# A change to a kernel

A Trainium2 kernel in raw Bass. Each change is traced through the code before it is run; then its result is given, and at the end why.

## The inputs

From the reference program:

~~~python
D_MODEL = 1024
BATCH = 1
SEQ = 512
DEPTH = 1
POOL_WIDTH = D_MODEL // 2
POOL_WINDOWS = (2, 4, 8, 16)
N_POOL_GROUPS = len(POOL_WINDOWS)
POOL_GROUP = POOL_WIDTH // N_POOL_GROUPS
N_HEADS = 8
HEAD_DIM = 64
ATTN_WIDTH = N_HEADS * HEAD_DIM
MOBA_BLOCK = 256
MOBA_TOPK = 3
Q_CHUNK = 32
D_FF = 4 * D_MODEL
N_BRANCHES = 2
IN_WIDTH = POOL_WIDTH + 3 * ATTN_WIDTH + N_BRANCHES * D_MODEL
EPS = 1e-6
NEG = -1e30
CHUNK = 64
D_CONV = D_MODEL
CONV_WIDTH = 31
SSM_EXPAND = 2
D_INNER = SSM_EXPAND * D_MODEL
N_SSM_HEADS = D_INNER // HEAD_DIM
D_STATE = 128
N_GROUPS = 4
SSM_CONV_WIDTH = 4
D_XBC = D_INNER + 2 * N_GROUPS * D_STATE
D_FF_2 = ((8 * D_MODEL // 3 + 255) // 256) * 256
IN_COLS = 2 * D_CONV + D_INNER + D_XBC + N_SSM_HEADS + 2 * D_MODEL
NORM_EPS = 1e-6
LN_EPS = 1e-5
_drawn_inputs = setup_inputs
def setup_inputs(seed=0):
    out = dict(first_inputs(seed))
    for name, value in second_inputs(seed + 1).items():
        if name != "x":
            out[name + "_2"] = value
    return out
def setup_inputs(seed=0):
    import zlib
    import numpy as np
    out = dict(_drawn_inputs(seed))
    spreads = {}
    factors = {'norm_mix_pre': 2.92,
     'b_gate': 8.0,
     'pool_scale': 3.743,
     'norm_mix_post': 3.606,
     'norm_mlp_pre': 4.129,
     'norm_mlp_post': 12.375,
     'b_ada_mix_2': 8.0,
     'norm_mix_w_2': 3.515,
     'conv_dw_b_2': 42.42,
     'conv_ln_w_2': 24.13,
     'conv_ln_b_2': 200.0,
     'ssm_conv_b_2': 59.146,
     'd_skip_2': 200.0,
     'ssm_norm_w_2': 18.254,
     'b_ada_ffn_2': 24.077,
     'norm_ffn_w_2': 8.0}
    for name, (base, spread) in spreads.items():
        noise = np.random.default_rng([zlib.crc32(name.encode()), seed]).standard_normal(out[name].shape)
        drawn = base * np.exp(spread * noise) if base else spread * noise
        out[name] = __import__('jax').numpy.asarray(drawn.astype(out[name].dtype))
    for name, factor in factors.items():
        out[name] = (out[name] * factor).astype(out[name].dtype)
    return out
~~~

## The kernel

This version passes the check below. Parts that the changes do not touch are left out, as marked.

~~~python
from contextlib import ExitStack
import numpy as np
import concourse.bass as bass
from concourse import mybir
F32 = mybir.dt.float32
F32R = mybir.dt.float32r
ACT = mybir.ActivationFunctionType
ALU = mybir.AluOpType
AX = mybir.AxisListType
P = 128
S = 512
D = 1024
KC = D // P
# ... lines 14 to 77 left out
def build(nc, x_in, w_in, cols_in, poolw_in, ada_in, c_in, out):
# ... lines 79 to 84 left out
    with ExitStack() as ctx:
# ... lines 86 to 172 left out
        sq = sb("sq", [P, 2, S])
# ... lines 174 to 179 left out
        sq_sum = dist[:, :]
        y_sq = [sq[:, 0, :], sq[:, 1, :], tmp[:, 0, :], tmp[:, 1, :]]
# ... lines 182 to 249 left out
        ysq_ready = sem("ysq_ready")
        sq_sum_step = sem("sq_sum_step")
# ... lines 252 to 359 left out
        def _(sp):
# ... lines 361 to 369 left out
            with sp.Fori(1, P_END // 2) as i:
# ... lines 371 to 383 left out
        def _(pool):
# ... lines 385 to 406 left out
            def panels_of(at, until):
                with pool.Fori(at, until) as i:
# ... lines 409 to 437 left out
        def _(pe):
# ... lines 439 to 589 left out
                            hp = slice(HEAD * head, HEAD * head + HEAD)
                            mm = pe.matmul(aux[3][hp, j * P:S], v_n[:, j * P + HEAD * head:j * P + HEAD * head + HEAD],
                                           probs_t[head][:, j, j * P:S], start=(j == 0), stop=(j == QT - 1))
                    mm.then_inc(pv_done, 2)
                if first:
                    first_pair()
                    tile_high(0, 1, 2, 4, 8, wide(2), a_hi, a_lo, first=True)
                    first_sums()
                    tile_high(0, 1, 3, 4, 8, wide(3), a_hi, a_lo, of=slice(0, KC // 2))
                    spread(0)
                    tile_low(0, 1, 2, 4, wide(2), a_hi, first=True)
                    third(3, 1)
                    scores(0)
                    third(3, 2)
                    scores(1)
                    third(4, 0)
                    scores(2)
                    third(4, 1)
                    scores(3)
                    third(4, 2)
                    turn_v()
                else:
                    tile_pair([(i, 0, j, 4, 8, wide(j)) for j in range(2)], a_hi, a_lo,
                              (a_hi_ready, 1), (a_lo_ready, 1), False)
                    g(2)
                    scores(0)
                    for part in range(3):
                        third(3, part)
                        scores(part + 1)
                    turn_v()
                    g(4)
                turned_behind = ((), (), (0, 1), (2,), (3,), (4,), (5,), (6, 7), ()) if first else \
                    ((0,), (1,), (2,), (3,), (4,), (5,), (6,), (7,), ())
                for n in range(9):
                    third(5 + n // 3, n % 3)
                    for m in turned_behind[n]:
                        turn_probs(m)
                values()
            pair_of_heads(0, True)
            with pe.Fori(1, PAIRS) as i:
                pair_of_heads(i, False)
            def branch_tiles(panel, t, k0):
                blocks = [[(4 * k + m, k0 + k) for k in range(4)] for m in range(4)]
                tile_pair([(0, P_BRANCH + panel, t + m, 0, 0, blocks[m]) for m in range(2)], b_hi, b_lo,
                          (b_hi_ready, k0 + 1), (b_lo_ready, k0 + 2), False)
                for m in range(2, 4):
                    tile(0, P_BRANCH + panel, t + m, 0, 0, blocks[m], b_hi, b_lo)
            t = T_BRANCH
            for panel in range(2):
                branch_tiles(panel, t, 0)
                t += 4
            pe.wait_ge(poolw_loaded, 16)
            for g4 in range(4):
                pe.wait_ge(win_ready, g4 + 1)
                pe.matmul(aux[g4][:, :], poolw[:, g4, :], pool_x[:, g4, :], start=True, stop=True) \
                    .then_inc(einsum_done, 1)
            for panel in range(2, 4):
                branch_tiles(panel, t, 4)
                t += 4
            with pe.Fori(0, 2) as i:
                tile_pair([(i, P_WOUT, T_WOUT + j, 2, 4, wide(j)) for j in range(2)], a_hi, a_lo,
                          (a_hi_ready, KC + 1), (a_lo_ready, KC + 1), True)
                for j in range(2, 4):
                    tile(i, P_WOUT + j // 2, T_WOUT + j, 2, 4, wide(j), a_hi, a_lo, first=j % 2 == 0)
            def keep_busy(bank, count):
                for _ in range(count):
                    pe.transpose(aux[bank][:, P:2 * P], ident[:, :], ident[:, :])
            def sums_of_sum(steps, squares_made=None):
                pe.wait_ge(sq_sum_step, steps)
                parts = [sq_sum]
                if squares_made is not None:
                    pe.wait_ge(ysq_ready, squares_made)
                    parts.append(sq[:, 1, :])
                for n, of in enumerate(parts):
                    for j in range(QT):
                        mm = pe.matmul(aux[0][:, j:j + 1], of[:, j * P:(j + 1) * P], ones[:, 0:1],
                                       start=(n == 0 and j == 0), stop=(n == len(parts) - 1 and j == QT - 1),
                                       skip_group_check=True)
                mm.then_inc(sum_done, 1)
            def keep_products(bank, count):
# ... lines 670 to 678 stand in the diff
                               start=True, stop=True)
            mm.then_inc(r_second, 1)
            def first_four():
                def product(j, k, weights, operand, start=False, stop=False):
                    w = slice((2 * k + j % 2) * P, (2 * k + j % 2 + 1) * P)
                    return pe.matmul(gemm_bank[(T_MLP + j) % 4][:, :], weights[(P_MLP + j // 2) % 2][:, w], operand[:, k, :],
                                     start=start, stop=stop)
                for n, k in enumerate(NEW_ORDER):
                    pe.wait_ge(a_hi_ready, 2 * KC + n + 1)
                    for j in range(4):
                        if n == 0:
                            pe.wait_ge(w_hi_ready, P_MLP + j // 2 + 1)
                            pe.wait_ge(bank_free[(T_MLP + j) % 4], (T_MLP + j) // 4 + 1)
                        product(j, k, whi, a_hi, start=(n == 0))
                        if j < 2:
                            if n == 0:
                                pe.wait_ge(w_lo_ready, P_MLP + 1)
                            product(j, k, wlo, a_hi)
                for n, k in enumerate(NEW_ORDER):
                    pe.wait_ge(a_lo_ready, 2 * KC + n + 1)
                    for j in range(2):
                        mm = product(j, k, whi, a_lo, stop=(n == KC - 1))
                        if n == KC - 1:
                            mm.then_inc(tile_done, 1)
                for k in NEW_ORDER:
                    product(2, k, whi, a_lo)
                for k in NEW_ORDER[:KC // 2]:
                    product(3, k, whi, a_lo)
                pe.wait_ge(sq_total, 6)
                for j in range(QT):
                    mm = pe.matmul(aux[0][:, j:j + 1], sq_acc[:, j * P:(j + 1) * P], ones[:, 0:1],
                                   start=(j == 0), stop=(j == QT - 1), skip_group_check=True)
                mm.then_inc(sum_done, 1)
                for k in NEW_ORDER[KC // 2:]:
                    product(3, k, whi, a_lo)
                tile_low(0, P_MLP + 1, T_MLP + 2, 8, wide(2), a_hi, first=True)
                spread(2)
                tile_low(0, P_MLP + 1, T_MLP + 3, 8, wide(3), a_hi)
            def mlp(i, first):
                if first:
                    first_four()
                else:
                    tile_pair([(i, P_MLP, T_MLP + j, 8, 16, wide(j)) for j in range(2)], a_hi, a_lo,
                              (a_hi_ready, 2 * KC + 1), (a_lo_ready, 2 * KC + 1), True)
                    for j in range(2, 4):
                        tile(i, P_MLP + 1, T_MLP + j, 8, 16, wide(j), a_hi, a_lo, first=j % 2 == 0)
                for j in range(4, 8):
                    tile(i, P_MLP + j // 2, T_MLP + j, 8, 16, wide(j), a_hi, a_lo, first=j % 2 == 0)
                tile_pair([(i, P_MLP + 4, T_MLP + 8 + j, 8, 16, wide(j)) for j in range(2)], b_hi, b_lo,
                          (b_hi_ready, KC + KC * i + 1), (b_lo_ready, 1 + KC + KC * i + 1), False)
                for j in range(2, 8):
                    tile(i, P_MLP + 4 + j // 2, T_MLP + 8 + j, 8, 16, wide(j), b_hi, b_lo, first=j % 2 == 0)
            def sums_of_parts():
                pe.wait_ge(sq_sum_step, 17)
                pe.wait_ge(gained_step, KC - 2)
                pe.wait_ge(cross_step, 2 * (KC - 2) + 1)
                for n, of in ((0, sq_sum), (1, gained_sum), (2, cross_sum)):
                    for j in range(QT):
                        mm = pe.matmul(aux[0][:, 3 * j + n:3 * j + n + 1], of[:, j * P:(j + 1) * P], ones[:, 0:1],
                                       start=(n == 0 and j == 0), stop=False, skip_group_check=True)
                mm.then_inc(early_sums, 1)
            def sums_of_last():
                pe.wait_ge(cross_step, 2 * (KC - 2) + 2)
                for j in range(QT):
                    pe.matmul(aux[0][:, 3 * j + 2:3 * j + 3], cross[:, j * P:(j + 1) * P], ones[:, 0:1],
                              start=False, stop=False, skip_group_check=True)
                pe.wait_ge(ysq_ready, 16)
                for j in range(QT):
                    mm = pe.matmul(aux[0][:, 3 * j:3 * j + 2], sq[:, 1, j * P:(j + 1) * P], one_gain2[:, :],
                                   start=False, stop=(j == QT - 1), skip_group_check=True)
                mm.then_inc(sum_done, 2)
            mlp(0, True)
            with pe.Fori(1, MLP_GROUPS) as i:
                mlp(i, False)
            sums_of_parts()
            sums_of_last()
            keep_busy(1, 3)
            spread(3)
            keep_busy(2, 5)
            pe.wait_ge(rinv_ready, 5)
# ... lines 759 to 893 left out
            with pe.Fori(1, GROUPS) as i:
# ... lines 895 to 976 left out
            def first_ffn_pair():
                slot = P_FFN % 2
                for k in range(KC):
# ... lines 980 to 989 left out
                    if k == 4:
                        pe.wait_ge(ffn_squares, 1)
                        for j in range(QT):
                            mm = pe.matmul(aux[0][:, j:j + 1], sq_sum[:, j * P:(j + 1) * P], ones[:, 0:1],
# ... lines 994 to 1018 left out
            for grp in range(FFN_GROUPS):
# ... lines 1020 to 1025 left out
                with pe.Fori(1 if grp == 0 else 0, FC // 2) as i:
# ... lines 1027 to 1032 left out
                if grp < FFN_GROUPS - 1:
                    with pe.Fori(0, 2) as i:
# ... lines 1035 to 1052 left out
            def last_sums(of, tiles, stop):
                for j in tiles:
                    mm = pe.matmul(aux[0][:, j:j + 1], of[:, j * P:(j + 1) * P], ones[:, 0:1],
                                   start=(of is sq_sum and j == 0), stop=(stop and j == tiles[-1]), skip_group_check=True)
# ... lines 1057 to 1069 left out
            pe.wait_ge(sq_sum_step, 33)
            last_sums(sq_sum, (0, 1, 2, 3), False)
# ... lines 1072 to 1074 left out
            pe.wait_ge(ysq_ready, 32)
            last_sums(sq[:, 1, :], (0, 1), True).then_inc(sum_done, 1)
# ... lines 1077 to 1083 left out
            pe.wait_ge(ysq_ready, 33)
            last_sums(sq[:, 1, :], (2, 3), True).then_inc(sum_done, 1)
# ... lines 1086 to 1088 left out
        def _(act):
# ... lines 1090 to 1125 left out
            with act.Fori(0, PAIRS) as i:
# ... lines 1127 to 1175 left out
            for i in range(2):
                for j in range(4):
                    act.wait_ge(tile_done, T_WOUT + 4 * i + j + 1)
                    act.wait_ge(sq_sum_step, 4 * i + max(j, 1))
                    act.activation(sq[:, j % 2, :], gemm_bank[(T_WOUT + j) % 4][:, :], ACT.Square).then_inc(ysq_ready, 1)
# ... lines 1181 to 1203 left out
            def mlp(i, first, last):
# ... lines 1205 to 1219 left out
                for j in range(8):
# ... lines 1221 to 1224 left out
                    if last:
                        act.wait_ge(y_step, 8 * i + j + 1)
                        act.wait_ge(sq_sum_step, 10 + max(j - 1, 0))
                        act.activation(sq[:, j % 2, :], y[:, j, :], ACT.Square).then_inc(ysq_ready, 1)
# ... lines 1229 to 1236 left out
            with act.Fori(1, MLP_GROUPS - 1) as i:
# ... lines 1238 to 1268 left out
            def ssm_group(i, first, last):
# ... lines 1270 to 1296 left out
                def c4_start(n):
# ... lines 1298 to 1301 left out
                    act.activation(sq[:, n % 2, :], src, ACT.Identity, bias=gc(G_SSM_B + n),
                                   scale=gc(G_SSM_W + SSM_TAPS * n + SSM_TAPS - 1)).then_inc(c4_init, 1)
                def c4_end(n):
                    j = 4 + n
                    act.wait_ge(freed(j), free_value(T_GRP + j) + 4 * i)
                    if n < 4:
# ... lines 1308 to 1310 left out
                        act.activation(e_row[n % 2], sq[:, n % 2, :], ACT.Silu).then_inc(silu_ready, 1)
                        act.wait_ge(silu_ready, 6 * i + n + 1)
                        act.activation(chunk(y_ssm, 4 * i + n), e_row[n % 2], ACT.Copy).then_inc(xcopy, 1)
                    else:
                        act.activation([b_t, c_t][n - 4], sq[:, n % 2, :], ACT.Silu).then_inc(silu_ready, 1)
# ... lines 1316 to 1376 left out
            zbuf = [tmp[:, 0, :], tmp[:, 1, :], sq[:, 0, :], sq[:, 1, :]]
# ... lines 1378 to 1384 left out
            with act.Fori(1, GROUPS - 1) as i:
# ... lines 1386 to 1474 left out
            for k in range(KC):
                act.wait_ge(h_ready, 2 * KC + k + 1)
                act.wait_ge(sq_sum_step, 18 + max(k - 1, 0))
                act.activation(sq[:, k % 2, :], h[:, k, :], ACT.Square).then_inc(ysq_ready, 1)
# ... lines 1479 to 1509 left out
            for grp in range(FFN_GROUPS):
                ffn_up(grp, 0, 0, 0, 0, 0), ffn_up(grp, 0, 1, 0, 0, 0)
                with act.Fori(0, FC // 2 - 1) as i:
# ... lines 1513 to 1517 left out
                for k in range(KC if grp < FFN_GROUPS - 1 else KC - 1):
                    if grp == FFN_GROUPS - 1:
                        act.wait_ge(h_ready, 4 * KC + k + 1)
                        act.wait_ge(sq_sum_step, 26 + max(k - 1, 0))
                        act.activation(sq[:, k % 2, :], h[:, k, :], ACT.Square).then_inc(ysq_ready, 1)
                    if p0 + k + 2 < P_END:
                        round_weights(0, p0 + k + 2, 0, t0 + k + 1, 0)
            for n, half in enumerate(HALF):
                tiles = slice(2 * n, 2 * n + 2)
                act.wait_ge(h_ready, 5 * KC + n)
                if n == 0:
                    act.wait_ge(sq_sum_step, 32)
                act.activation(sq[:, 1, half], h[:, KC - 1, half], ACT.Square).then_inc(ysq_ready, 1)
# ... lines 1531 to 1534 left out
        def _(dve):
# ... lines 1536 to 1564 left out
            for b in range(4):
                dve.sem_inc(bank_free[b], 1)
            dve.sem_inc(b_lo_ready, 1)
# ... lines 1568 to 1589 left out
            dve.sem_inc(sq_ready, 2)
# ... lines 1591 to 1599 left out
            with dve.Fori(0, PAIRS) as i:
# ... lines 1601 to 1610 left out
                        n = P * (qt + 1)
                        for head in range(2):
                            u = 2 * qt + head
                            dve.wait_ge(s_done, 8 * i + u + 1)
                            dve.scalar_tensor_tensor(probs[head][:, qt, 0:n], dist[:, S - n:S],
                                                     slopes[:, bass.ds(2 * i + head, 1)],
                                                     aux[head][:, 0:n], ALU.mult, ALU.add).then_inc(s_read, 1)
                        for head in range(2):
                            u = 2 * qt + head
                            dve.wait_ge(s_read, 8 * i + u + 1)
                            dve.tensor_reduce(neg_max[:, u:u + 1], probs[head][:, qt, 0:n], AX.X, ALU.max, negate=True) \
                                .then_inc(max_ready, 1)
                    if qt == 3:
                        store(3, chunk(pool_x, i))
                    if qt >= 1:
                        n = P * qt
                        for head in range(2):
                            u = 2 * qt - 2 + head
                            dve.wait_ge(exp_ready, 8 * i + u + 1)
                            dve.reciprocal(row_inv[:, u:u + 1], row_sum[:, u:u + 1]).then_inc(inv_step, 1)
                        for head in range(2):
                            u = 2 * qt - 2 + head
                            dve.wait_ge(inv_step, 8 * i + u + 1)
                            dve.tensor_scalar(probs[head][:, qt - 1, 0:n], probs[head][:, qt - 1, 0:n], row_inv[:, u:u + 1],
                                              None, ALU.mult).then_inc(probs_ready, 1)
                store(4, chunk(gates, 4 * i))
                store(5, chunk(gates, 4 * i + 1))
                store(6, chunk(gates, 4 * i + 2))
                store(7, chunk(gates, 4 * i + 3))
                dve.wait_ge(b_hi_ready, i + 1)
                dve.tensor_tensor(chunk(b_lo, i), aux[3][:, :], chunk(b_hi, i).bitcast(F32), ALU.subtract) \
                    .then_inc(b_lo_ready, 1)
            steps = 0
            dve.wait_ge(bank_free[3], 1 + 2 * PAIRS)
            for g in range(4):
                src = pool_x[:, g, :]
                if g:
                    dve.wait_ge(win_ready, g)
                for lvl in range(g + 1):
                    d = 1 << lvl
                    dst = win[lvl % 2]
                    dve.tensor_copy(dst[:, 0:d], src[:, 0:d]).then_inc(win_step, 1)
                    dve.tensor_tensor(dst[:, d:S], src[:, d:S], src[:, 0:S - d], ALU.add).then_inc(win_step, 1)
                    steps += 2
                    dve.wait_ge(win_step, steps)
                    src = dst
                w = 2 << g
                head_w = win[(g + 1) % 2]
                dve.tensor_tensor(head_w[:, 0:w - 1], src[:, 0:w - 1], recip_count[:, 0:w - 1], ALU.mult) \
                    .then_inc(win_step, 1)
                steps += 1
                dve.wait_ge(win_step, steps)
                dve.tensor_tensor(pool_x[:, g, 0:w - 1], head_w[:, 0:w - 1], pool_x[:, g, 0:w - 1], ALU.subtract) \
                    .then_inc(win_step, 1)
                steps += 1
                dve.wait_ge(win_step, steps)
                dve.scalar_tensor_tensor(pool_x[:, g, w - 1:S], src[:, w - 1:S], 1.0 / w, pool_x[:, g, w - 1:S],
                                         ALU.mult, ALU.subtract).then_inc(win_ready, 1)
            def gated_attention(m):
                dve.wait_ge(gate_ready, 2 * m + 1)
                dve.wait_ge(bank_free[m % 4], free_value(T_BRANCH + m))
                dve.tensor_tensor(gates[:, 8 + m, :], gates[:, 8 + m, :], y_attn[:, m, :], ALU.mult).then_inc(m_step, 1)
            for m in range(KC - 1):
                gated_attention(m)
            for g in range(4):
                dve.wait_ge(b_hi_ready, 4 + g + 1)
                dve.scalar_tensor_tensor(b_lo[:, 4 + g, :], aux[g][:, :], col("pool_scale", g),
                                         b_hi[:, 4 + g, :].bitcast(F32), ALU.mult, ALU.subtract).then_inc(b_lo_ready, 1)
            gated_attention(KC - 1)
            dve.wait_ge(gate_ready, 2 * KC)
            for m in range(KC):
                bank = gemm_bank[m % 4][:, :]
                dve.wait_ge(tile_done, T_BRANCH + 8 + m + 1)
                dve.tensor_tensor(bank, gates[:, m, :], bank, ALU.mult).then_inc(m_step, 1)
                dve.wait_ge(m_step, KC + m + 1)
                dve.tensor_tensor(a_raw[:, m, :], gates[:, 8 + m, :], bank, ALU.add).then_inc(m_ready, 1)
                dve.wait_ge(m_ready, m + 1)
                dve.sem_inc(bank_free[m % 4], 1)
                for k in range(max(m - 1, 0), m if m < KC - 1 else KC):
                    dve.wait_ge(a_hi_ready, KC + k + 1)
# ... lines 1691 to 1701 stand in the diff
            dve.wait_ge(r_ready, 2)
            dve.wait_ge(a_lo_ready, 16)
            for n, k in enumerate(NEW_ORDER):
                bank = aux[2 + n % 2][:, :]
                if k not in pool_step:
                    dve.tensor_tensor(bank, y[:, k, :], aux[1][:, :], ALU.mult).then_inc(post_step, 1)
                    dve.wait_ge(post_step, n + 1)
                    step = bank
                else:
                    dve.wait_ge(pool_scaled, n - 4)
                    step = pool_step[k]
                dve.tensor_tensor(h[:, k, :], h[:, k, :], step, ALU.add).then_inc(h_ready, 1)
            dve.sem_inc(post_step, 3)
            for n, k in enumerate(NEW_ORDER):
                low_parts(2 * KC + n - k, "norm_mlp_pre", (k,))
            dve.wait_ge(sq_ready, 2 * KC)
            for n in range(2, KC - 1):
                if n > 2:
                    dve.wait_ge(sq_total, n - 2)
                dve.tensor_tensor(aux[3][:, :], aux[3][:, :], new_sq[n], ALU.add).then_inc(sq_total, 1)
            dve.wait_ge(pool_pair, 1)
            dve.wait_ge(sq_total, 5)
            dve.tensor_tensor(sq_acc, aux[3][:, :], new_sq[0], ALU.add).then_inc(sq_total, 1)
            root_row(2)
            def ada_product(i, n):
                w, m = ada_w[n % ADA_SLOTS], 3 * (n // 2)
                def whole_tile(at, m):
                    return dve.tensor_tensor_reduce(w[:, at:at + D], w[:, at:at + D], c_row, 1.0, 0.0, ALU.mult, ALU.add,
                                                    mod_part[:, m:m + 1])
                dve.wait_ge(ada_loaded[n % ADA_SLOTS], 16 * (ADA_PIECES // ADA_SLOTS * i + n // ADA_SLOTS + 1))
                if n == 0 and not (isinstance(i, int) and i == 0):
                    dve.wait_ge(mod_ready, i)
                if n % 2 == 0:
                    whole_tile(0, m)
                    dve.tensor_tensor_reduce(w[:, D:], w[:, D:], c_row[:, 0:S], 1.0, 0.0, ALU.mult, ALU.add,
                                             mod_half[:, :]).then_inc(ada_used, 1)
                else:
                    dve.wait_ge(ada_used, ADA_PIECES * i + n)
                    dve.tensor_tensor_reduce(w[:, 0:S], w[:, 0:S], c_row[:, S:D], 1.0, mod_half[:, :], ALU.mult, ALU.add,
                                             mod_part[:, m + 1:m + 2])
                    whole_tile(S, m + 2).then_inc(ada_used, 1)
            def add_mod(i):
                dve.wait_ge(ada_used, ADA_PIECES * i + ADA_PIECES)
                dve.tensor_tensor(mod[:, bass.ds(12 * i, 12)] if not isinstance(i, int) else mod[:, 12 * i:12 * i + 12],
                                  mod_part[:, :],
                                  cols[:, bass.ds(COLS["b_ada"] + 12 * i, 12)], ALU.add).then_inc(mod_ready, 1)
            def mlp(i, first, last):
                for j in range(8):
                    t = T_MLP + j
                    dve.wait_ge(tile_done, t + 16 * i + 1)
                    bank = gemm_bank[t % 4][:, :]
                    value = first_relu if first and j == 0 else bank
                    dve.scalar_tensor_tensor(value, bank, 0.0, r_row, ALU.max, ALU.mult).then_inc(relu_ready, 1)
                    if first and j == 0:
                        dve.wait_ge(relu_ready, 1)
                        dve.sem_inc(bank_free[t % 4], 1)
                    n = j - ADA_FIRST if first else j
                    if 0 <= n < ADA_PIECES - ADA_DOWN[not first]:
                        ada_product(i, n)
                    dve.wait_ge(act_step, 8 * i + j + 1)
                    dve.tensor_tensor(b_lo[:, j, :], value, b_hi[:, j, :].bitcast(F32), ALU.subtract) \
                        .then_inc(b_lo_ready, 1)
                    if not (first and j == 0):
                        dve.wait_ge(b_lo_ready, 1 + KC + KC * i + j + 1)
                        dve.sem_inc(bank_free[t % 4], 1)
                for j in range(8):
                    t = T_MLP + 8 + j
                    bank = gemm_bank[t % 4][:, :]
                    dve.wait_ge(tile_done, t + 16 * i + 1)
                    if first:
                        dve.tensor_copy(y[:, j, :], bank).then_inc(y_step, 1)
                    else:
                        dve.tensor_tensor(y[:, j, :], y[:, j, :], bank, ALU.add).then_inc(y_step, 1)
                    dve.wait_ge(y_step, 8 * i + j + 1)
                    dve.sem_inc(bank_free[t % 4], 1)
                    if j < ADA_DOWN[not first]:
                        ada_product(i, ADA_PIECES - ADA_DOWN[not first] + j)
                    if j == (7 if first else 6):
                        add_mod(i)
                    if last:
# ... lines 1782 to 1785 left out
                    if last and j < 7:
# ... lines 1787 to 1790 left out
                        dve.wait_ge(ysq_ready, 8 + j + 1)
                        dve.wait_ge(sq_sum_step, 10 + j)
                        dve.tensor_tensor(sq_sum if j == 6 else sq_part, sq_part, sq[:, j % 2, :], ALU.add) \
                            .then_inc(sq_sum_step, 1)
# ... lines 1795 to 1811 left out
            with dve.Fori(1, MLP_GROUPS - 1) as i:
                mlp(i, False, False)
            dve.memset(sq_part, 0.0).then_inc(sq_sum_step, 1)
# ... lines 1815 to 1881 left out
            def ssm_group(i, first, last):
# ... lines 1883 to 1910 left out
                for q in range(2):
# ... lines 1912 to 1916 left out
                    dve.sem_inc(freed(2 * q), 1)
# ... lines 1918 to 1925 left out
                def conv4(n):
                    j = 4 + n
                    acc = sq[:, n % 2, :]
# ... lines 1929 to 2013 left out
            def gated_outputs(i):
                for q in range(4):
# ... lines 2016 to 2018 left out
                    dve.tensor_tensor(yk, yk, [tmp[:, 0, :], tmp[:, 1, :], sq[:, 0, :], sq[:, 1, :]][q], ALU.mult) \
# ... lines 2020 to 2022 left out
            with dve.Fori(1, GROUPS - 1) as i:
# ... lines 2024 to 2097 left out
            def add_gated(k, t, part, n, done_count):
# ... lines 2099 to 2105 left out
                dve.sem_inc(bank_free[t % 4], 1)
            def add_square(k, first, n):
                dve.wait_ge(ysq_ready, n + k + 1)
                dve.wait_ge(sq_sum_step, first + k)
                dve.tensor_tensor(sq_sum, sq_sum, sq[:, k % 2, :], ALU.add).then_inc(sq_sum_step, 1)
            dve.memset(sq_sum, 0.0).then_inc(sq_sum_step, 1)
# ... lines 2112 to 2124 left out
            dve.wait_ge(ysq_ready, 24)
            dve.wait_ge(sq_sum_step, 25)
            dve.tensor_tensor(sq_sum, sq_sum, sq[:, 1, :], ALU.add).then_inc(ffn_squares, 1)
# ... lines 2128 to 2139 left out
            def first_ffn_up():
# ... lines 2141 to 2153 left out
                dve.sem_inc(bank_free[(T_FFN + 1) % 4], 1)
# ... lines 2155 to 2157 left out
            def ffn_up(grp, i, j, t_it, n_it):
# ... lines 2159 to 2167 left out
                dve.sem_inc(bank_free[(t + 1) % 4], 1)
# ... lines 2169 to 2172 left out
            for grp in range(FFN_GROUPS):
# ... lines 2174 to 2178 left out
                with dve.Fori(0, FC // 2 - 1) as i:
                    ffn_up(grp, i, 2, 4, 2), ffn_up(grp, i, 3, 4, 2)
                ffn_up(grp, 0, FC - 1, 0, 0)
                if grp == FFN_GROUPS - 1:
                    dve.memset(sq_sum, 0.0).then_inc(sq_sum_step, 1)
# ... lines 2184 to 2295 left out
~~~

## The check

Each version is built for the chip and then run in the instruction-level simulator with its race detector on. The run must end, and the outputs must be finite and agree with the reference within bounds. A version can fail by a data race, a semaphore race, a deadlock, NaN or inf, wrong values, a read of memory that it has not written, or a refusal by the build. The simulator fills memory that was never written with NaN and refuses most reads of bytes that still belong to an earlier tile.

## Change 1, to the kernel above

~~~diff
--- before.py
+++ after.py
@@ -670,9 +670,8 @@
                 for _ in range(count):
                     pe.matmul(aux[bank][:, :], whi[P_MLP % 2][:, 0:P], whi[P_MLP % 2][:, 0:S], start=True, stop=True)
             pe.wait_ge(w_hi_ready, P_MLP + 1)
-            keep_products(1, 6)
-            sums_of_sum(9)
-            keep_products(1, 3)
+            sums_of_sum(KC, KC)
+            keep_products(1, 4)
             spread(1)
             for j in range(QT):
                 mm = pe.matmul(aux[0][:, j * P:(j + 1) * P], rinv[:, j:j + 1].to_broadcast([P, P]), ident[:, :],
@@ -1691,11 +1690,12 @@
                     dve.tensor_tensor(a_lo[:, k, :], a_raw[:, k, :], a_hi[:, k, :].bitcast(F32), ALU.subtract) \
                         .then_inc(a_lo_ready, 1)
             dve.memset(sq_sum, 0.0).then_inc(sq_sum_step, 1)
-            with dve.Fori(0, 2) as i:
-                for j in range(4):
-                    dve.wait_ge(ysq_ready, 4 * i + j + 1)
-                    dve.wait_ge(sq_sum_step, 4 * i + j + 1)
-                    dve.tensor_tensor(sq_sum, sq_sum, sq[:, j % 2, :], ALU.add).then_inc(sq_sum_step, 1)
+            for j in range(KC - 1):
+                dve.wait_ge(ysq_ready, j + 1)
+                dve.wait_ge(sq_sum_step, j + 1)
+                dve.tensor_tensor(sq_sum, sq_sum, sq[:, j % 2, :], ALU.add).then_inc(sq_sum_step, 1)
+            dve.wait_ge(sq_sum_step, KC)
+            dve.sem_inc(sq_sum_step, 1)
             for b in range(4):
                 dve.wait_ge(bank_free[b], 1 + (T_WOUT + 8) // 4)
             inverse(1)
~~~

### Trace

1. Hunks in order.
- PE tail after W_out: `keep_products(1, 6)` goes. `sums_of_sum(9)` becomes `sums_of_sum(KC, KC)`, with KC = 1024 // 128 = 8. The trailing `keep_products(1, 3)` becomes 4. Touched: `aux[0]`, `aux[1]`, `sq_sum` (an alias of `dist`), `sq[:, 1, :]`, and semaphores `sq_sum_step`, `ysq_ready`, `sum_done`.
- DVE: a `Fori` of 2 x 4 adds becomes a Python loop of 7 adds, then `dve.wait_ge(sq_sum_step, KC)` and `dve.sem_inc(sq_sum_step, 1)`. Touched: `sq_sum`, `sq[:, 0/1, :]`, `sq_sum_step`, `ysq_ready`.

2. DVE counts. `dve.memset(sq_sum, 0.0).then_inc(sq_sum_step, 1)` gives 1.
- j=0 waits ysq 1 and step 1, adds `sq[:,0,:]`, step becomes 2.
- j=1 waits 2 and 2, adds `sq[:,1,:]`, step becomes 3.
- j=3 waits 4 and 4, step becomes 5.
- j=6 waits 7 and 7, adds `sq[:,0,:]`, step becomes 8.

The new wait for 8 then holds until add 6 is complete, and `sem_inc` makes 9. The old loop also ended at 9 (memset plus 8 adds). The later `dve.memset(sq_part, 0.0).then_inc(sq_sum_step, 1)` still makes 10, which agrees with ACT's `sq_sum_step, 10 + max(j - 1, 0)`. Each add waits for the previous one, so the read-modify-write of `sq_sum` never relies on DVE issue order, which the Trainium skill's Vector engine page says is not enough for a read after a write.

3. ACT side: does any square overwrite a slot too early? The lines are `act.wait_ge(sq_sum_step, 4 * i + max(j, 1))` and the Square into `sq[:, j % 2, :]`. Number the squares n = 4i + j.
- n=0 and n=1 wait 1.
- n=2 waits 2: add 0 has read slot 0.
- n=4 waits 5: add 3 is done, more than the needed add 2.
- n=6 waits 6: add 4 is done, slot 0 free.
- n=7 waits 7: add 5 is done, slot 1 free.

All these values are still reached by the memset and the adds, not by the extra `sem_inc`, since 7 is add 5 and 8 is add 6. `sem_inc` only makes 9, which no printed ACT wait in this loop uses. The slots are safe.

4. PE operands: does the second part read square 7 and nothing else? `pe.wait_ge(sq_sum_step, 8)` means adds 0 to 6 are complete in `sq_sum`. `pe.wait_ge(ysq_ready, 8)` needs all eight squares: ACT increments once per square, 4 x 2 = 8, and the next stage starts at `ysq_ready, 8 + j + 1`, so 8 is the end of this stage. Square 7 has j=3, i=1, so it lies in slot 3 % 2 = 1, and `parts.append(sq[:, 1, :])` reads that slot. No ninth square can be there yet: the next printed square into `sq` waits for `y_step` and step 10. Squares 0 to 6 are in the sum, square 7 is in the slot: each counted once.

5. PE accumulation flags. There are eight matmuls into `aux[0][:, j:j+1]`. Only n=0, j=0 has `start`; n=1, j=3 has `stop`. By the Trainium skill's PSUM page, a first matmul clears the written-bits of the whole 2 KiB bank in the quadrants it writes. So columns 1 to 3 of part 0 find clear bits and overwrite. Part 1 finds bits set on columns 0 to 3 and adds. No second `start` occurs within the group, so no partial sum is lost. Column j is the sum over channels of `sq_sum` plus that of square 7, for tokens jP to (j+1)P.

Legality: each operand is an SBUF slice of 128 x 128 against `ones[:, 0:1]`. `sq` is made by the same `sb("sq", [P, 2, S])` whose slot 1 is used in this operand position with `ones` in `last_sums(sq[:, 1, :], ...)`. Output is one fp32 column, inside the bank. `mm.then_inc(sum_done, 1)` still fires once, on the last of the eight, and matmuls finish in order per the tensor engine page.

6. Is `aux[0]` free when the sums start, now that six `keep_products` no longer precede them? Those wrote `aux[1]` only, and ran on the same queue; they ordered nothing with another engine. The einsum result in `aux[0]` is read by the DVE's `b_lo[:, 4 + g, :]` line, incrementing `b_lo_ready`; that precedes the later branch tiles, which PE waits for with `(b_lo_ready, k0 + 2)`, k0 = 4. Its `b_hi` conversion is covered because that DVE line waits `b_hi_ready, 4 + g + 1`. Closed.

7. `keep_products(1, 4)` writes `aux[1]` while ACT may read `aux[0]` for the root that `inverse(1)` uses: different banks, as each aux row spans `S` = 512 fp32 columns, a whole bank. `pe.wait_ge(w_hi_ready, P_MLP + 1)` stays ahead of it, so the `whi` panel is written; its consumer tiles come later on PE. `spread(1)` follows, body left out.

8. Waits dropped with the old add 7. DVE used to wait `ysq_ready` 8 before going on. Now it reaches the `bank_free[b]` waits, possibly before square 7 has been made, and then `inverse(1)`. The `bank_free` thresholds are unchanged, with their increments left out. `inverse` has its body left out; PE's `sum_done` arrives only after `ysq_ready` 8, and the values the DVE then uses, through `r_ready, 2`, come from the sum. No printed DVE line in between touches `sq`.

9. Can a later writer hit `sq[:, 1, :]` or `sq_sum` while PE still reads? Previously slot 1 was finished when step reached 9; now 9 can precede PE's read. The printed later writers are ACT's last-mlp squares, behind `y_step`, and DVE memsets. They follow MLP products, which need `a_hi_ready` past 2 KC, fed by `h` after `r_ready` 2, fed by the row derived from these sums. That chain passes `sum_done`. `y_sq` also aliases the slots; its users are left out, as are Pool's lines.

10. Semaphore order. PE's wait for 8 can find 8 or 9; 8 is always add 6, since all increments of `sq_sum_step` here come from one DVE chain, each behind a wait for the preceding value, the `sem_inc` included. Deadlock: add 6 needs square 6, which needs step 6 (add 4); square 7 needs add 5; PE needs add 6 and square 7; all W_out tiles are already issued before this PE wait. No cycle.

11. Weighing. No fault is found. The riskiest new access is PE's read of `sq[:, 1, :]`; it is closed for the write by `pe.wait_ge(ysq_ready, squares_made)` with 8, and for overwriting by `mm.then_inc(sum_done, 1)` feeding the chain of step 9. The remaining doubt is an unprinted user of step 9 or `y_sq`. The forecast is that the version passes.

Verdict before the run: it passes the check (chance of passing: 90 in 100).

### Result

The version passed the check.

## Why change 1 passed

A near version failed with a semaphore race:

~~~text
SemaphoreRace: PE (I-1378) waits for semaphore $159 sq_sum_step >= 8, which can be met by DVE (I-8198) (incremented it to 6), DVE (I-8201) (incremented it to 7), DVE (I-8204) (incremented it to 8) and also by DVE (I-8198) (incremented it to 6), DVE (I-8201) (incremented it to 7), DVE (I-8205) (incremented it to 9): on hardware the wait may pass after either.
~~~

From that version to this one:

~~~diff
--- before.py
+++ after.py
@@ -1695,4 +1695,5 @@
                 dve.wait_ge(sq_sum_step, j + 1)
                 dve.tensor_tensor(sq_sum, sq_sum, sq[:, j % 2, :], ALU.add).then_inc(sq_sum_step, 1)
+            dve.wait_ge(sq_sum_step, KC)
             dve.sem_inc(sq_sum_step, 1)
             for b in range(4):
~~~

The weakest place is the last increment of `sq_sum_step`. PE now reads `sq_sum` after a wait for 8, and add j leaves the count at j + 2: the memset makes 1 and add 6 makes 8. `dve.sem_inc(sq_sum_step, 1)` only keeps the old total of 9 and writes no data.

In this version `dve.wait_ge(sq_sum_step, KC)` stands before it, so the increment cannot come before add 6 is complete. A count of 8 then always means all seven adds.

The near version lacks that line alone. Its message says PE's wait `>= 8` can be met by I-8198, I-8201 and I-8204, or by I-8198, I-8201 and I-8205. By their counts 6, 7, 8 and 9 these are likely adds 4, 5, 6 and the `sem_inc`. The rule, that the wait may pass after either, comes from the message. The Trainium skill's PSUM page gives the ground: a sequencer increment does not show that an earlier engine instruction has completed. PE could then read `sq_sum` without the seventh square; that outcome was not run.

The eighth square has its own guard, `pe.wait_ge(ysq_ready, squares_made)` with 8, and lies in slot 1, which `parts.append(sq[:, 1, :])` reads.

The trace in hindsight. The forecast was right. Steps 2 and 10 decided it: the wait holds the `sem_inc` behind add 6, so 8 is always add 6, exactly what the near version loses. Step 11 ranked the read of `sq[:, 1, :]` as riskiest, though the near run failed at PE's wait for 8, which guards `sq_sum` and which the `sem_inc` could meet.

Step 10 is too wide in "each behind a wait for the preceding value": the memset that makes 1 has no printed wait on `sq_sum_step` before it. The seven adds and the `sem_inc` do, waiting for 1 to 8.

Step 9's list of printed later writers is too short. It omits the DVE add into `sq_sum if j == 6 else sq_part`, the adds of `add_square`, the DVE add into `sq_sum` that increments `ffn_squares`, the `c4_start` write into `sq[:, n % 2, :]` and ACT's later squares of `h`. They stand in the code after the first MLP products or later, so its conclusion is not changed by them.

Steps 7, 8 and 9 rested partly on left-out lines: `spread`, `inverse`, the users of `y_sq` and Pool. The pass settles for the simulator that no race was found there; it says nothing about the chip.

To carry over. When a bare semaphore increment replaces a dropped operation to keep later counts, check that it stands behind a wait or an explicit drain that shows the preceding operation complete, or is ordered after the consumer's wait for that count; otherwise a consumer waiting for that operation's count can be released by the bare increment instead.
